# A change to a kernel

A Trainium2 kernel in Tile. Each change is traced through the code before it is run; then its result is given, and at the end why.

## The inputs

From the reference program:

~~~python
D_MODEL = 1024
BATCH = 1
SEQ = 2048
DEPTH = 1
CTX_LEN = 256
GRID_W = 64
RET_HEADS = 4
RET_DK = 128
RET_DV = 128
RET_CHUNK = 128
RET_W = RET_HEADS * RET_DV
RET_SCALE = RET_DK ** -0.5
ATT_HEADS = 8
ATT_KV_HEADS = 2
ATT_GROUP = ATT_HEADS // ATT_KV_HEADS
ATT_HD = 64
ATT_W = ATT_HEADS * ATT_HD
ATT_SCALE = ATT_HD ** -0.5
Q_BLOCK = 128
MIX_W = RET_W + ATT_W
D_FF = 4 * D_MODEL
ROPE_BASE = 10000.0
EPS = 1e-6
RQ_OFF = 0
RK_OFF = RQ_OFF + RET_HEADS * RET_DK
RV_OFF = RK_OFF + RET_HEADS * RET_DK
RG_OFF = RV_OFF + RET_W
AQ_OFF = RG_OFF + RET_W
AK_OFF = AQ_OFF + ATT_W
AV_OFF = AK_OFF + ATT_KV_HEADS * ATT_HD
D_IN = AV_OFF + ATT_KV_HEADS * ATT_HD
SPLIT_IDX = [RK_OFF, RV_OFF, RG_OFF, AQ_OFF, AK_OFF, AV_OFF]
kernel_name = "hybrid_retention_gqa_dit_layer"
_drawn_inputs = setup_inputs
def setup_inputs(seed: int = 0) -> dict:
    key = jax.random.key(seed)
    ks = jax.random.split(key, 17)
    f32 = jnp.float32
    nrm = lambda k, shape, s: jax.random.normal(k, shape, f32) * s
    base_rate = -(5.0 + jnp.arange(RET_HEADS, dtype=f32)) * np.float32(np.log(2.0))
    return {
        "x": nrm(ks[0], (BATCH, SEQ, D_MODEL), 1.0),
        "c": nrm(ks[1], (BATCH, D_MODEL), 1.0),
        "ctx": nrm(ks[2], (BATCH, CTX_LEN, D_MODEL), 1.0),
        "c_ctx": nrm(ks[3], (D_MODEL,), 1.0),
        "w_mod": nrm(ks[4], (DEPTH, D_MODEL, 6 * D_MODEL), 0.01),
        "b_mod": nrm(ks[5], (DEPTH, 6 * D_MODEL), 0.02),
        "norm1_g": 1.0 + nrm(ks[6], (DEPTH, D_MODEL), 0.02),
        "norm2_g": 1.0 + nrm(ks[7], (DEPTH, D_MODEL), 0.02),
        "w_in": nrm(ks[8], (DEPTH, D_MODEL, D_IN), D_MODEL ** -0.5),
        "w_out": nrm(ks[9], (DEPTH, MIX_W, D_MODEL), MIX_W ** -0.5),
        "ret_log_rate": base_rate[None, None, :] + nrm(ks[10], (DEPTH, 2, RET_HEADS), 0.05),
        "ret_gn_g": 1.0 + nrm(ks[11], (DEPTH, RET_W), 0.02),
        "q_norm_g": 1.0 + nrm(ks[12], (DEPTH, ATT_HD), 0.02),
        "k_norm_g": 1.0 + nrm(ks[13], (DEPTH, ATT_HD), 0.02),
        "w_ff1": nrm(ks[14], (DEPTH, D_MODEL, D_FF), D_MODEL ** -0.5),
        "w_ff2": nrm(ks[15], (DEPTH, D_FF, D_MODEL), D_FF ** -0.5),
        "final_norm_g": 1.0 + nrm(ks[16], (D_MODEL,), 0.02),
    }
def setup_inputs(seed=0):
    import zlib
    import numpy as np
    out = dict(_drawn_inputs(seed))
    spreads = {}
    factors = {'ctx': 4.538,
     'c_ctx': 7.475,
     'norm1_g': 8.0,
     'norm2_g': 8.0,
     'ret_gn_g': 8.0,
     'q_norm_g': 8.0,
     'k_norm_g': 8.0,
     'final_norm_g': 2.86}
    for name, (base, spread) in spreads.items():
        noise = np.random.default_rng([zlib.crc32(name.encode()), seed]).standard_normal(out[name].shape)
        drawn = base * np.exp(spread * noise) if base else spread * noise
        out[name] = jnp.asarray(drawn.astype(out[name].dtype))
    for name, factor in factors.items():
        out[name] = (out[name] * factor).astype(out[name].dtype)
    return out
~~~

## The kernel

This version passes the check below. Parts that the changes do not touch are left out, as marked.

~~~python
import math
from contextlib import ExitStack
import numpy as np
import concourse.bass as bass
import concourse.tile as tile
from concourse import mybir
from concourse._compat import with_exitstack
from concourse.masks import make_identity
F32 = mybir.dt.float32
F32R = mybir.dt.float32r
F16 = mybir.dt.float16
BF16 = mybir.dt.bfloat16
# ... lines 13 to 15 left out
AX = mybir.AxisListType
PSUM = bass.MemoryType.PSUM
DRAM = bass.MemoryType.DRAM
P = 128
D = 1024
KT = D // P
SEQ = 2048
CTX = 256
NT = SEQ // P
# ... lines 25 to 28 left out
HD = 64
DFF = 4096
EPS = 1e-6
# ... lines 32 to 36 left out
C_RQ, C_RK, C_RV, C_RG, C_AQ, C_AKV = 0, 512, 1024, 1536, 2048, 2560
# ... lines 38 to 42 left out
def layer_kernel(ctx: ExitStack, tc: tile.TileContext, a: dict, out: bass.AP):
    nc = tc.nc
    mm = nc.tensor.matmul
    const = ctx.enter_context(tc.tile_pool(name="const", bufs=1, reuse_waits="tile"))
# ... lines 47 to 49 left out
    def split(hi, lo, src, eng=None):
        nc.scalar.activation(hi, src, AF.Copy)
        (eng or nc.vector).tensor_tensor(lo, src, f32(hi), op=ALU.subtract)
    def split16(hi, lo, src, eng=None):
        nc.scalar.activation(hi, src, AF.Copy)
        (eng or nc.vector).tensor_tensor(lo, src, hi, op=ALU.subtract)
    half = const.tile([P, 8], F32, name="half")
    nc.gpsimd.memset(half, -0.5)
    def rsqrt(pool, src, n, scale, tag):
        v, y = (pool.tile([P, 8], F32, name=f"r{x}_{tag}", tag=f"r{x}")[:, :n] for x in "vy")
        nc.gpsimd.tensor_scalar(v, src, scale, EPS, op0=ALU.mult, op1=ALU.add)
        nc.gpsimd.tensor_tensor(y, v, half[:, :n], op=ALU.pow)
        return y
    def scratch(name, n, shape, dtype=F32):
        return [dram.tile(shape, dtype, name=f"{name}{i}", tag=f"{name}{i}") for i in range(n)]
    rk_d = scratch("rk", NK, [P, 512])
    rv_d = scratch("rv", NK, [P, 512])
    rg_d = scratch("rg", NT, [P, 512])
    aq_d = scratch("aq", NT, [P, 2, 4, P], F16)
    qt_d = scratch("qt", NT, [P, 512])
    kt_d = scratch("kt", NT, [P, 512])
    av_d = dram.tile([P, 2, NK, HD], F32, name="av", tag="av")
    sf_d = scratch("sf", NT, [P, 512])
    vm_d = dram.tile([P], F32, name="vm", tag="vm")
    sm_d = dram.tile([P, 6], F32, name="smd", tag="smd")
# ... lines 75 to 81 stand in the diff
    s1 = const.tile([P, 2, KT], F32, name="s1")
    a2 = const.tile([P, KT], F32, name="a2")
    s2 = const.tile([P, KT], F32, name="s2")
# ... lines 85 to 91 stand in the diff
        nc.vector.tensor_scalar_max(x, x, 1e-15)
        nc.vector.tensor_single_scalar(x.bitcast(I32), x.bitcast(I32), 0x7F800000, op=ALU.bitwise_and)
    keep = ctx.enter_context(ExitStack())
    kp = keep.enter_context(tc.tile_pool(name="kp", bufs=1, reuse_waits="tile"))
    ks = kp.tile([P, 2, NK * P], F16, name="ks")
    wv = kp.tile([P, 2, NK, VW + 1], F16, name="wv")
# ... lines 98 to 101 left out
    class Group:
        def __init__(self, n, t, g):
            self.n, self.t, self.g = n, t, g
            self.p, self.hi, self.lo, self.s, self.m = {}, {}, {}, {}, {}
        def load(self, pool=None, tag="qr", bufs=4):
            self.qr = (pool or qp).tile([P, 2, 4, P], F16, name="qr", tag=tag, bufs=bufs)
# ... lines 108 to 124 left out
        def maximum(self, i):
            h, r = i // 9, i % 9
            m = self.m.pop(i)
            if r < 8:
                src, dst = m, self.nm[:, h, r // 4, r % 4 : r % 4 + 1]
            else:
                src, dst = m.rearrange("p (e k) -> p e k", e=2), self.nm[:, h, :, 4]
# ... lines 132 to 137 left out
        def turn(self):
# ... lines 139 to 143 left out
        def rows2(self):
            lo = self.qr[96:, 1]
# ... lines 146 to 156 left out
        def cast(self, j):
            hi = self.hi[j] = pp.tile([P, 2, 512], F16, name="phi", tag="phi")
            nc.scalar.activation(hi, self.p[j], AF.Copy)
        def low(self, j, i=None):
            if i in (None, 0):
                self.lo[j] = pp.tile([P, 2, 512], F16, name="plo", tag="plo")
            lo, p, hi = self.lo[j], self.p[j], self.hi[j]
# ... lines 164 to 167 left out
        def values(self, j):
# ... lines 169 to 172 left out
            hi, lo = self.hi.pop(j), self.lo.pop(j)
# ... lines 174 to 188 left out
        def combine(self, ats):
            if self.g == 0:
                ats[self.t] = room_tile("ma")
            at = ats[self.t][:, 4 * HD * self.g : 4 * HD * (self.g + 1)]
# ... lines 193 to 197 left out
    with ExitStack() as st:
        xp = st.enter_context(tc.tile_pool(name="xp", bufs=4, reuse_waits="tile"))
        tp = st.enter_context(tc.tile_pool(name="tp", bufs=2, reuse_waits="tile"))
        hp = st.enter_context(tc.tile_pool(name="hp", bufs=6, reuse_waits="tile"))
        wp = st.enter_context(tc.tile_pool(name="wp", bufs=6, reuse_waits="tile"))
        sg = st.enter_context(tc.tile_pool(name="sg", bufs=3, reuse_waits="tile"))
        op = st.enter_context(tc.tile_pool(name="op", bufs=2, reuse_waits="tile"))
        sm = st.enter_context(tc.tile_pool(name="sm", bufs=3, reuse_waits="tile"))
        one = st.enter_context(tc.tile_pool(name="one", bufs=1, reuse_waits="tile"))
        psM = st.enter_context(tc.tile_pool(name="psM", bufs=1, space=PSUM, reuse_waits="tile"))
        psT = st.enter_context(tc.tile_pool(name="psT", bufs=2, space=PSUM, reuse_waits="tile"))
        psO = st.enter_context(tc.tile_pool(name="psO", bufs=5, space=PSUM, reuse_waits="tile"))
# ... lines 210 to 226 left out
            def __init__(self, q, b):
                self.q, self.w = q, {}
                self.b = b[:, q % 2 * self.W : (q % 2 + 1) * self.W]
# ... lines 230 to 267 left out
            def add(i, k):
                w = x.pop((i, k))
                if k == 0:
                    x["acc"] = one.tile([P, 512], F32, name="macc", tag="mb")
                for r in range(2):
                    c, acc = cc[:, k + r, :1], x["acc"]
                    if k + r == 0:
                        nc.vector.tensor_scalar_mul(acc, w[:, r], c)
                    else:
                        nc.vector.scalar_tensor_tensor(acc, w[:, r], c, acc, op0=ALU.mult, op1=ALU.add)
                if (i, k) != (1, KT - 2):
                    load(*((i, k + 2) if k + 2 < KT else (1, 0)))
# ... lines 280 to 282 left out
                    x["ps"] = psM.tile([P, 512], F32, name="mps", tag="mps")
# ... lines 284 to 314 left out
            ss = sm.tile([P, k], F32, name="ss", tag=f"ss{k}", bufs=2)
# ... lines 316 to 319 left out
                junk = tp.tile([P, D], BF16, name="junk", tag="junk", bufs=1)
# ... lines 321 to 356 left out
            hi = wp.tile([P, 2, 512], F32R, name="whi", tag="whi")
            lo = wp.tile([P, 2, 512], F32R, name="wlo", tag="wlo")
# ... lines 359 to 362 left out
        g2 = one.tile([P, 2, 2, HD], F32, name="g2")
# ... lines 364 to 380 left out
            t1 = op.tile([P, 512], F32, name="t1", tag="t1")
            t2 = op.tile([P, 512], F32, name="t2", tag="t2")
# ... lines 383 to 409 left out
        later = []
        def post(col, kind, i, ps):
# ... lines 412 to 419 left out
                y = op.tile([P, 512], F32, name="ys", tag="ys")
# ... lines 421 to 446 left out
                y = op.tile([P, 512], F32, name="ys", tag="ys")
# ... lines 448 to 457 left out
                y = op.tile([P, 512], F32, name="ys", tag="ys")
# ... lines 459 to 472 left out
            else:
# ... lines 474 to 489 left out
                def turn(kn=kn):
# ... lines 491 to 495 left out
        def value_parts():
# ... lines 497 to 513 left out
            def scale():
# ... lines 515 to 539 left out
        def ff_scales():
            x = {}
            def spread():
                w = xp.tile([P, D], F32, name="fs", tag="x", bufs=6)
# ... lines 544 to 558 left out
            def scales():
                b = x["b"] = sm.tile([P, 16], F32, name="fsb", tag="fsb", bufs=1)
                nc.vector.tensor_reduce(
                    b[:, 10:16], x["m"].rearrange("p (q a) -> p a q", a=6), axis=AX.X, op=ALU.max
                )
                nc.vector.tensor_copy(b[:, :4], b[:, 10:14])
                w1, w2, ma, ms, h, c = (b[:, i : i + 1] for i in range(6))
                nc.vector.scalar_tensor_tensor(h, ma, 32.0, ms, op0=ALU.mult, op1=ALU.add)
                nc.vector.tensor_scalar_mul(h, h, 1.001)
                nc.vector.tensor_tensor(c, ma, ms, op=ALU.add)
                nc.vector.scalar_tensor_tensor(c, w1, 1025.0, c, op0=ALU.mult, op1=ALU.mult)
                for v in (w1, w2, h, c):
                    binade(v)
                nc.vector.reciprocal(b[:, 6:7], h)
                nc.vector.tensor_scalar_mul(b[:, 6:7], b[:, 6:7], 4096.0)
                for v in (a2, s2):
                    nc.vector.tensor_scalar_mul(v, v, b[:, 6:7])
                nc.vector.reciprocal(sc1, w1)
                nc.vector.tensor_scalar_mul(sc1, sc1, 4096.0)
                nc.vector.reciprocal(b[:, 7:8], c)
# ... lines 579 to 593 stand in the diff
                nc.vector.tensor_reduce(m, g, axis=AX.X, op=ALU.max, apply_absolute_value=True)
                for v in (w, y, m):
                    binade(v)
                nc.vector.tensor_scalar_mul(y, y, 2.0**-10)
                nc.vector.tensor_tensor(gns[:, 0:1], y, y, op=ALU.mult)
# ... lines 599 to 602 left out
                nc.vector.reciprocal(t, sco)
                for i, v in enumerate((y, inv)):
                    h = xp.tile([P, D], F32, name="fh", tag="x", bufs=6)
                    nc.vector.tensor_scalar(h, g, t, v, op0=ALU.mult, op1=ALU.mult)
                    nc.sync.dma_start(g1_d[i].unsqueeze(0), h[:1])
            return [spread, scales, output_scales]
        def decay_tables():
            x = {}
            def load():
                x["rel"] = xp.tile([P, 4, P], F32, name="rel", tag="x", bufs=6)
                nc.sync.dma_start(x["rel"], a["rel"])
                w = x["w"] = xp.tile([P, D], F32, name="dw", tag="x", bufs=6)
                nc.sync.dma_start(w[:, :8], a["ret_log_rate"][0].rearrange("a b -> (a b)").partition_broadcast(P))
                nc.sync.dma_start(w[:, 8:10], a["pos"])
            def rates():
                w = x["w"]
                lr, u, w1, ln, z, zz, lg, big = (w[:, 8 * i : 8 * i + 8] for i in (0, 2, 3, 4, 5, 6, 7, 8))
# ... lines 620 to 648 left out
            def rest():
# ... lines 650 to 667 left out
        def products(ps, h, w, width, ks):
            hi, lo = h
            for k in ks:
                wh, wl = (x[:, k % 2, :width] for x in w[k // 2])
# ... lines 672 to 674 left out
        def start():
# ... lines 676 to 678 left out
            pairs = [load_x(G[i : i + 2]) for i in range(0, len(G), 2)]
            hs, w, begun, raw = new_h(G), [], {}, []
# ... lines 681 to 720 left out
        hs, w, begun = start()
# ... lines 722 to 779 left out
        for fn in later:
            fn()
    attn = ctx.enter_context(ExitStack())
    side = ctx.enter_context(ExitStack())
    def pool(stack, name, bufs=1, **kw):
        return stack.enter_context(tc.tile_pool(name=name, bufs=bufs, reuse_waits="tile", **kw))
# ... lines 786 to 791 left out
    sm = pool(side, "sm2", 3, side="right")
    xp = pool(side, "wx", 2, side="right")
    banks = ctx.enter_context(ExitStack())
# ... lines 795 to 810 left out
    def bank(i, shape=(P, 4, P)):
        return psX.tile(list(shape), F32, name=f"bank{i}", tag=f"bank{i}")
    events = {}
    def on(k, phase, fn, *args):
        events.setdefault((k, phase), []).append((fn, args))
    def run(k, phase):
        for fn, args in events.pop((k, phase), ()):
# ... lines 818 to 823 left out
        while what not in settled:
            link()
    def rsqrt_chain(src, n, scale, tag, chain=chain, eps=EPS):
        v, y = (sm.tile([P, n], F32, name=f"c{x}_{tag}", tag=f"c{x}_{tag}") for x in "vy")
        chain.append(lambda: nc.gpsimd.tensor_scalar(v, src, scale, eps, op0=ALU.mult, op1=ALU.add))
        chain.append(lambda: nc.gpsimd.tensor_tensor(y, v, half[:, :n], op=ALU.pow))
        return y
# ... lines 831 to 868 left out
    def room_tile(tag, dtype=F32, shape=(P, 512)):
        return rp.tile(list(shape), dtype, name=tag, tag=tag, bufs=BUFS.get(tag, 1))
# ... lines 871 to 911 left out
            nc.vector.tensor_tensor(new("at", c), x.pop(("ps", c)), dT, op=ALU.mult)
# ... lines 913 to 944 left out
            nc.gpsimd.tensor_tensor(o, o, x["gate", c], op=ALU.mult)
# ... lines 946 to 988 left out
    rest = []
    def rest_steps(n):
        for _ in range(min(n, len(rest))):
            fn, *args = rest.pop(0)
            fn(*args)
# ... lines 994 to 998 left out
        def fetch(k, n):
            w = xp.tile([P, 2, 512], F32, name="wos", tag="xr", bufs=3)
            src = a["w_out"][0, k * P : (k + 2) * P, n * 512 : (n + 1) * 512]
            nc.sync.dma_start(w, src.rearrange("(k p) n -> p k n", p=P))
            w_[k, n], w_[k + 1, n] = w[:, 0], w[:, 1]
        def gate(k, n):
            g = w_["g", k // 4][:, n * 512 : (n + 1) * 512]
            nc.gpsimd.tensor_tensor(w_[k, n], w_[k, n], g, op=ALU.mult)
        def part(k, n, i):
            c = slice(n * 512, (n + 1) * 512)
            if i == 0:
                nc.scalar.activation(wo[:, k, 0, c], w_[k, n], AF.Copy)
            else:
                nc.vector.tensor_tensor(wo[:, k, 1, c], w_[k, n], wo[:, k, 0, c], op=ALU.subtract)
# ... lines 1013 to 1023 left out
    def output_tile(t, k, last):
# ... lines 1025 to 1032 left out
                nc.tensor.transpose(y["ps"][:, q], src[:, q * P : (q + 1) * P], ident)
        def part(w, i):
            y[w, i] = room_tile(w + "hl"[i], F16, (P, 4, P))
            if i == 0:
                nc.scalar.activation(y[w, 0], y["ps"], AF.Copy)
            else:
                nc.vector.tensor_tensor(y[w, 1], y["ps"], y[w, 0], op=ALU.subtract)
        def product(n, k):
# ... lines 1041 to 1043 left out
            hi, lo = y[w, 0][:, k % 4], y[w, 1][:, k % 4]
            wh, wl = (wo[:, k, i, n * 512 : (n + 1) * 512] for i in range(2))
# ... lines 1046 to 1048 left out
        def add(n):
            c = slice(n * 512, (n + 1) * 512)
            xc = y["x"][:, c]
            nc.vector.scalar_tensor_tensor(xc, y["acc", n], sco, xc, op0=ALU.mult, op1=ALU.add)
        def square(n):
            if n == 0:
                y["ss"] = sm.tile([P, 2], F32, name="ss", tag="ss")
            c = slice(n * 512, (n + 1) * 512)
            junk = xp.tile([P, 512], F32, name="junk", tag="u")
            nc.scalar.activation(junk, y["x"][:, c], AF.Square, accum_out=y["ss"][:, n : n + 1])
        def store_x():
            nc.sync.dma_start(x1_d[t], y["x"])
        def root():
            ss = y["ss"]
# ... lines 1063 to 1071 left out
                nc.tensor.transpose(y["ps"][:, i], y["x"][:, (4 * q + i) * P : (4 * q + i + 1) * P], ident)
# ... lines 1073 to 1075 left out
            nc.vector.tensor_tensor(u, y["ps"], bc(a2[:, s].unsqueeze(2), [P, 4, P]), op=ALU.mult)
# ... lines 1077 to 1092 left out
        for j, at in enumerate(places):
# ... lines 1094 to 1096 left out
        made = k + places[15] + 1
# ... lines 1098 to 1100 left out
        on(made + 1, "late", root)
        on(made + 4, "late", norm)
        if last:
            for q in range(2):
                rest.extend([(f, q) for f in (transpose_x, modulate, shift_, store_h)])
            return made, made + 5
        for q in range(2):
            at = k + (31 if t == 1 else 27) + q
            on(at, "pe", transpose_x, q)
            on(at + 1, "early", modulate, q)
            on(at + 1, "late", shift_, q)
            on(at + 2, "dma", store_h, q)
        return made, at + 3
    halves = [list(range(NT - 1, NT // 2 - 1, -1)), list(range(NT // 2 - 1, -1, -1))]
    def h_pair(hf, j):
        x = {}
        def fetch(g):
            w = xp.tile([P, KT, P], F32, name="hb", tag="hb", bufs=2)
            nc.sync.dma_start(w, h2_d[halves[hf][j + 4 * g]])
            x[f"b1{g + 1}"], x[f"b2{g + 1}"] = w[:, :4], w[:, 4:]
        def add(to, p, q, at=None):
# ... lines 1122 to 1141 stand in the diff
    done = attention()
    retention(24)
    output_weights(44)
    for n, t in enumerate(range(NT - 1, -1, -1)):
        made_at, last = output_tile(t, R0 + 43 + RF * n, n == NT - 1)
        if t in halves[0][4:]:
# ... lines 1148 to 1342 stand in the diff
                run(k, phase)
# ... lines 1344 to 1437 stand in the diff
    def freqs(n):
        return (np.float32(10000.0) ** (-np.arange(n, dtype=f) / f(n))).astype(f)
    ang = (t[:, None] * freqs(64)).astype(f)
    c, s = np.cos(ang).astype(f), np.sin(ang).astype(f)
    ret = np.stack([np.concatenate([c, c], 1), np.concatenate([-s, s], 1)], 1)
    row = np.repeat(np.arange(SEQ // 64, dtype=f), 64)
    col = np.tile(np.arange(64, dtype=f), SEQ // 64)
# ... lines 1445 to 1482 left out
~~~

## The check

Each version is built for the chip and then run in the instruction-level simulator with its race detector on. The run must end, and the outputs must be finite and agree with the reference within bounds. A version can fail by a data race, a semaphore race, a deadlock, NaN or inf, wrong values, a read of memory that it has not written, or a refusal by the build. The simulator fills memory that was never written with NaN and refuses most reads of bytes that still belong to an earlier tile. Tile gives a tile its slot at its first write; tiles of one tag take their slots in the order in which the code first writes them, while other ready work may be reordered; a deadlock over slots is found when the kernel is built. The race detector takes semaphore waits and drains, with what follows from them, as order. Queue order serves between TensorE's matmuls and transposes, except in the row-tile case below; on another engine it does not order a compute instruction's write after an earlier compute instruction's read, whatever the distance. It also counts as data races, when nothing orders them, two engines on one PSUM bank and 32-partition quadrant, reads included; two matmuls from different row tiles of one tiling mode into one bank and quadrant; and two Pool instructions in which different Q7 cores both read or both write the same 16 partitions, the cores being counted from each operand's start partition. A wait on an engine's compute instruction covers its earlier compute instructions. Most reads of SBUF or PSUM bytes last written under another tensor's name are refused, padding included.

## Change 1, to the kernel above

~~~diff
--- before.py
+++ after.py
@@ -75,7 +75,9 @@
     g1_d = [dram.tile([D], F32, name=f"g1d{i}", tag=f"g1d{i}") for i in range(2)]
     h2_d = scratch("h2", NT, [P, KT, P])
     x1_d = scratch("x1", NT, [P, D])
-    hf_d = [scratch(f"hf{i}", 7, [P, 2, 4, 512], F16) for i in range(2)]
+    hf_d = scratch("hf", 7, [P, 2, 4, 512], F16)
+    u_d = [scratch(f"u{i}", 2, [4, P, 4, 4, P]) for i in range(4)]
+    wf_d = [scratch(f"wf{i}", 7, [P, 4, 2, 512], F16) for i in range(4)]
     gs_d = dram.tile([D], F32, name="gs", tag="gs")
     gate_d = [dram.tile([D], F32, name=f"gate{r}", tag=f"gate{r}") for r in range(2)]
     a1 = const.tile([P, 2, KT], F32, name="a1")
@@ -85,7 +87,7 @@
     wmx = const.tile([P, 88], F32, name="wmx")
     sc1 = const.tile([P, 1], F32, name="sc1")
     scu = const.tile([P, 1], F32, name="scu")
-    sc2 = const.tile([P, 1], F32, name="sc2")
+    scw = const.tile([P, 1], F32, name="scw")
     gns = const.tile([P, 2], F32, name="gns")
     sco = const.tile([P, 1], F32, name="sco")
     def binade(x):
@@ -579,15 +581,13 @@
                 nc.vector.tensor_scalar_mul(b[:, 7:8], b[:, 7:8], 64.0)
                 nc.vector.tensor_tensor(scu, h, w1, op=ALU.mult)
                 nc.vector.scalar_tensor_tensor(scu, scu, 2.0**-24, b[:, 7:8], op0=ALU.mult, op1=ALU.mult)
-                g, m = x["g", 1], b[:, 8:9]
-                nc.vector.tensor_reduce(m, g, axis=AX.X, op=ALU.max, apply_absolute_value=True)
-                binade(m)
-                nc.vector.scalar_tensor_tensor(w2, m, 2.0, w2, op0=ALU.mult, op1=ALU.mult)
-                nc.vector.reciprocal(m, w2)
-                nc.vector.tensor_scalar(g, g, m, 8192.0, op0=ALU.mult, op1=ALU.mult)
+                nc.vector.reciprocal(scw, w2)
+                nc.vector.tensor_scalar_mul(scw, scw, 4096.0)
+                g, t = x["g", 1], b[:, 8:9]
+                nc.vector.tensor_tensor(t, c, c, op=ALU.mult)
+                nc.vector.tensor_scalar_mul(t, t, 2.0**-24)
+                nc.vector.tensor_scalar(g, g, t, w2, op0=ALU.mult, op1=ALU.mult)
                 nc.sync.dma_start(gs_d.unsqueeze(0), g[:1])
-                nc.vector.tensor_tensor(sc2, c, c, op=ALU.mult)
-                nc.vector.scalar_tensor_tensor(sc2, sc2, 2.0**-25, w2, op0=ALU.mult, op1=ALU.mult)
             def output_scales():
                 b, g = x["b"], x["g", 0]
                 w, y, m, t = (b[:, i : i + 1] for i in (14, 15, 8, 9))
@@ -1122,20 +1122,24 @@
             x[to] = x[at] if at else xp.tile([P, 4, P], F32, name="hs", tag="hu", bufs=3)
             nc.gpsimd.tensor_tensor(x[to], x[p], x[q], op=ALU.subtract)
         def form(i, w):
+            if hf == 1:
+                f = hs[1, i][:, :, :, j * P : (j + 1) * P]
+                split16(f[:, 0], f[:, 1], x[w], nc.gpsimd if i % 2 else nc.vector)
+                return
             f = xp.tile([P, 2, 4, P], F16, name="hp", tag="hp", bufs=2)
             split16(f[:, 0], f[:, 1], x[w], nc.gpsimd)
             x["made"] = i, f
         def store():
             if "made" in x:
                 i, f = x.pop("made")
-                nc.sync.dma_start(hf_d[hf][i][:, :, :, j * P : (j + 1) * P], f)
+                nc.sync.dma_start(hf_d[i][:, :, :, j * P : (j + 1) * P], f)
         steps = [(fetch, 0), (fetch, 1), (add, "t1", "b12", "b11"), (form, 0, "b11"), (add, "t2", "b22", "t1")]
         steps += [(form, 5, "t1"), (add, "t3", "b22", "b12", "b12"), (form, 1, "t2"), (add, "t4", "b21", "t2", "t1")]
         steps += [(form, 3, "b21"), (form, 2, "t3"), (form, 6, "b22"), (form, 4, "t4")]
         def step(fn, *at):
             store()
             fn(*at)
-        return [lambda at=at: step(*at) for at in steps] + [store]
+        return [lambda at=at: step(*at) for at in steps] + [store] * (hf == 0)
     for i in range(3):
         on(18 + i, "begin", more_keys, 0, i)
         on(26 + 4 * i, "late", more_keys, 1, i)
@@ -1148,195 +1152,354 @@
             for i, step in enumerate(h_pair(0, 11 - t)):
                 on(last + (2 + i if i < 2 else 4 + 2 * i), "dma" if i < 2 else "late", step)
     FB = 256
-    NF = FB // P
     NB = DFF // FB
-    NM = NT // 2
-    ff = {}
+    AHEAD = 6
+    ITEMS = [(b, (0,)) for b in range(AHEAD)] + [(b, (0, 1)) for b in range(AHEAD, NB)]
+    ITEMS += [(b, (1,)) for b in range(AHEAD)]
+    PLACE = {b % NB: ((b - AHEAD) // 4, (b - AHEAD) % 4) for b in range(AHEAD, AHEAD + NB)}
+    ff = {"job": 0}
     early_ff = ctx.enter_context(ExitStack())
     late_ff = ctx.enter_context(ExitStack())
+    class Ring:
+        def __init__(self, *slots):
+            self.slots, self.n = [], 0
+            for slot in slots:
+                self.extend(*slot)
+        def extend(self, pool, tag, n):
+            self.slots += [(pool, tag, n)] * n
+            self.n = 0
+        def tile(self, shape, dtype, name):
+            pool, tag, n = self.slots[self.n % len(self.slots)]
+            self.n += 1
+            return pool.tile(list(shape), dtype, name=name, tag=tag, bufs=n)
+    hs = {}
     def open_early():
         attn.close()
         keep.close()
-        ff["h"] = pool(early_ff, "fh", 7)
-        ff["w1"] = pool(early_ff, "fw", 7)
-        ff["r"] = pool(early_ff, "fr")
-        ff["ps1"] = pool(early_ff, "fp1", 4, space=PSUM)
+        ff["h"] = [pool(early_ff, "fh0", 7)]
+        ff["w"] = Ring((pool(early_ff, "fw"), "w", 7))
+        ff["r"] = Ring((pool(early_ff, "fr"), "r", 6))
+        ff["ps"] = Ring((pool(early_ff, "fp1", space=PSUM), "p", 4))
     def open_late():
         room.close()
-        ff["w2"] = pool(late_ff, "fw2", 4, side="right")
-        ff["s"] = pool(late_ff, "fs", 4, side="right")
-        ff["up"] = pool(late_ff, "fq", 6, side="right")
-        ff["a"] = pool(late_ff, "fa", 8, side="right")
-        ff["x"] = pool(late_ff, "fx", 1, side="right")
+        ff["h"].append(pool(late_ff, "fh1", 7, side="right"))
+        ff["w"].extend(pool(late_ff, "fw2", side="right"), "w", 3)
+        ff["r"].extend(pool(late_ff, "fr2", side="right"), "r", 5)
+        ff["ps"].extend(pool(late_ff, "fp2", space=PSUM), "p", 2)
         ff["sm"] = pool(late_ff, "fsm", 2, side="right")
-        ff["ps2"] = [pool(late_ff, "fp2", 2, space=PSUM)]
         one = pool(late_ff, "f1", 1, side="right")
         ff["g2"] = one.tile([P, D], F32, name="g2b")
         nc.sync.dma_start(ff["g2"], gs_d.partition_broadcast(P))
         ff["fg"] = one.tile([P, D], F32, name="fgb")
         nc.sync.dma_start(ff["fg"], a["final_norm_g"].partition_broadcast(P))
-    raw1, w1, w2, hs = {}, {}, {}, {}
-    def fetch_w1(b):
-        f0 = b % NB * FB
+        for i in range(7):
+            hs[1, i] = ff["h"][1].tile([P, 2, 4, 512], F16, name="hf", tag="hf")
+    raw1, w1 = {}, {}
+    def fetch_w1(n):
+        if n >= len(ITEMS):
+            return
+        f0 = ITEMS[n][0] * FB
         for i in range(2):
             w = xp.tile([P, D], F32, name="w1r", tag="xr", bufs=3).rearrange("p (k n) -> p k n", k=4)
             src = a["w_ff1"][0, i * 512 : (i + 1) * 512, f0 : f0 + FB]
             nc.sync.dma_start(w, src.rearrange("(k p) n -> p k n", p=P))
             for j in range(2):
-                raw1[b, f"a{j + 1}{i + 1}"] = w[:, :, j * P : (j + 1) * P]
-    def sum_w1(b, to, x, y, op):
-        s = raw1[b, to] = xp.tile([P, 4, P], F32, name="w1s", tag="w1s", bufs=4)
-        nc.gpsimd.tensor_tensor(s, raw1[b, x], raw1[b, y], op=op)
+                raw1[n, f"a{j + 1}{i + 1}"] = w[:, :, j * P : (j + 1) * P]
+    def sum_w1(n, to, x, y, op):
+        if n < len(ITEMS):
+            s = raw1[n, to] = xp.tile([P, 4, P], F32, name="w1s", tag="w1s", bufs=4)
+            nc.gpsimd.tensor_tensor(s, raw1[n, x], raw1[n, y], op=op)
     SUMS1 = [("s1", "a21", "a22", ALU.add), ("s2", "s1", "a11", ALU.subtract)]
     SUMS1 += [("s3", "a11", "a21", ALU.subtract), ("s4", "a12", "s2", ALU.subtract)]
     FORMS1 = ["a11", "s2", "s3", "a12", "a22", "s1", "s4"]
-    def form_w1(b, i):
-        w = w1[b, i] = ff["w1"].tile([P, 2, 4, P], F16, name="w1f", tag="w1f")
-        src = raw1[b, FORMS1[i]]
-        nc.scalar.activation(w[:, 0], src, AF.Copy, scale=sc1)
-        nc.vector.scalar_tensor_tensor(w[:, 1], src, sc1, w[:, 0], op0=ALU.mult, op1=ALU.subtract)
-    queue2 = [(b, i, n) for b in range(2 * NB) for i in range(NF) for n in range(2)]
-    fetched, made = [], []
-    first2 = {}
-    def fetch_first():
-        for i in range(NF):
-            first2[i] = xp.tile([P, D], F32, name="w2r", tag="hb", bufs=2)
-            nc.sync.dma_start(first2[i], a["w_ff2"][0, i * P : (i + 1) * P, :])
-        for n in range(2):
-            first2["g", n] = xp.tile([P, 512], F32, name="g2h", tag="hu", bufs=3)
-            nc.sync.dma_start(first2["g", n], gs_d[n * 512 : (n + 1) * 512].partition_broadcast(P))
-    def gate_first(i, n):
-        w = first2[i][:, n * 512 : (n + 1) * 512]
-        nc.gpsimd.tensor_tensor(w, w, first2["g", n], op=ALU.mult)
-    def fetch_w2():
-        if len(fetched) < 2 * NF:
-            fetched.append(None)
-        elif len(fetched) < len(queue2):
-            b, i, n = queue2[len(fetched)]
-            f0 = b % NB * FB
-            w = ff["s"].tile([P, 512], F32, name="ws", tag="ws")
-            c = slice(n * 512, (n + 1) * 512)
-            nc.sync.dma_start(w, a["w_ff2"][0, f0 + i * P : f0 + (i + 1) * P, c])
-            fetched.append(w)
-    def make_w2(ahead=2):
-        if len(made) == len(queue2):
-            return
-        while len(fetched) < min(len(made) + 1 + ahead, len(queue2)):
-            fetch_w2()
-        b, i, n = queue2[len(made)]
-        c = slice(n * 512, (n + 1) * 512)
-        w = fetched[len(made)] if b else first2[i][:, c]
-        made.append(None)
-        if n == 0:
-            w2[b, i] = [ff["w2"].tile([P, D], F16, name=f"w2{x}", tag=f"w2{x}") for x in ("hi", "lo")]
-        hi, lo = w2[b, i]
-        if b:
-            nc.gpsimd.tensor_tensor(w, w, ff["g2"][:, c], op=ALU.mult)
-        split16(hi[:, c], lo[:, c], w)
-    def fetch_h(hf, i):
-        h = hs[i] = ff["h"].tile([P, 2, 4, 512], F16, name="hf", tag="hf")
-        nc.sync.dma_start(h, hf_d[hf][i])
-    us, pu = {}, {}
-    accs = []
-    def up_part(b, i, k):
+    def form_w1(n, i):
+        if n < len(ITEMS):
+            w = w1[n, i] = ff["w"].tile([P, 2, 4, P], F16, "w1f")
+            src = raw1.pop((n, FORMS1[i])) if i > 2 else raw1[n, FORMS1[i]]
+            nc.scalar.activation(w[:, 0], src, AF.Copy, scale=sc1)
+            nc.vector.scalar_tensor_tensor(w[:, 1], src, sc1, w[:, 0], op0=ALU.mult, op1=ALU.subtract)
+    def fetch_h(i):
+        h = hs[0, i] = ff["h"][0].tile([P, 2, 4, 512], F16, name="hf", tag="hf")
+        nc.sync.dma_start(h, hf_d[i])
+    pu = {}
+    stores = []
+    def up_part(n, i, hf, k):
         if k == 0:
-            pu[i] = ff["ps1"].tile([P, 512], F32, name="pu", tag="pu")
-        whi, wlo = (w1[b, i][:, x, k] for x in range(2))
-        hi, lo = (hs[i][:, x, k] for x in range(2))
-        mm(pu[i], whi, hi, start=k == 0, stop=False)
-        mm(pu[i], whi, lo, start=False, stop=False)
-        mm(pu[i], wlo, hi, start=False, stop=k == 3)
-    def new_r(name):
-        return ff["r"].tile([P, 512], F32, name=name, tag="v" if name == "v" else "r", bufs=1 if name == "v" else 5)
-    rs = {}
-    def relu(f, tg):
-        r = rs[f, tg]
-        nc.scalar.activation(r, r, AF.Relu, scale=scu)
-        nc.gpsimd.tensor_tensor(r, r, r, op=ALU.mult)
-    def up_split(f, tg):
-        us[f, tg] = [ff["up"].tile([P, 512], F16, name=f"u{x}", tag=f"u{x}") for x in ("hi", "lo")]
-        split16(*us[f, tg], rs.pop((f, tg)))
-    def up_out(i):
-        ps = pu.pop(i)
+            pu[hf, i] = ff["ps"].tile([P, 512], F32, "pu")
+        whi, wlo = (w1[n, i][:, x, k] for x in range(2))
+        hi, lo = (hs[hf, i][:, x, k] for x in range(2))
+        mm(pu[hf, i], whi, hi, start=k == 0, stop=False)
+        mm(pu[hf, i], whi, lo, start=False, stop=False)
+        mm(pu[hf, i], wlo, hi, start=False, stop=k == 3)
+    def up_out(n, i, hf):
+        ps = pu.pop((hf, i))
+        def new_r():
+            return ff["r"].tile([P, 512], F32, "r")
         def add(to, x):
             nc.vector.tensor_tensor(to, ps, x, op=ALU.add)
             return to
+        def done(r, f, tg):
+            nc.scalar.activation(r, r, AF.Relu, scale=scu)
+            nc.gpsimd.tensor_tensor(r, r, r, op=ALU.mult)
+            stores.append((ff["job"], ITEMS[n][0], hf, 2 * tg + f, r))
         if i == 0:
-            pu["v"] = new_r("v")
-            nc.scalar.activation(pu["v"], ps, AF.Copy)
+            pu[hf, "v"] = new_r()
+            nc.scalar.activation(pu[hf, "v"], ps, AF.Copy)
         elif i == 1:
-            pu["q"] = add(new_r("q"), pu["v"])
+            pu[hf, "q"] = add(new_r(), pu[hf, "v"])
         elif i == 2:
-            rs[1, 0] = add(new_r("w"), pu["q"])
+            pu[hf, "w"] = add(new_r(), pu[hf, "q"])
         elif i == 3:
-            rs[0, 0] = add(new_r("r"), pu["v"])
-            relu(0, 0)
+            done(add(new_r(), pu[hf, "v"]), 0, 0)
         elif i == 4:
-            pu["w"] = rs[1, 0]
-            rs[1, 0] = add(new_r("r"), pu["w"])
-            relu(1, 0)
+            done(add(new_r(), pu[hf, "w"]), 1, 0)
         elif i == 5:
-            rs[1, 1] = add(pu["w"], pu["w"])
-            relu(1, 1)
-            add(pu["q"], pu["q"])
+            done(add(pu[hf, "w"], pu[hf, "w"]), 1, 1)
+            add(pu[hf, "q"], pu[hf, "q"])
         elif i == 6:
-            rs[0, 1] = add(pu["q"], pu["q"])
-            relu(0, 1)
-    SPLIT_AFTER = {4: (0, 0), 5: (1, 0), 7: (1, 1), 10: (0, 1)}
-    FORMS_AT = [(0, 0), (1, 0), (3, 0), (5, 0)]
-    def down(b, m, n, acc):
-        c = slice(n * 512, (n + 1) * 512)
-        ps = ff["ps2"][(2 * m + n) // 2 % len(ff["ps2"])].tile([P, 512], F32, name="pd", tag="pd")
-        for f in range(NF):
-            uh, ul = (x[:, m % 4 * P : (m % 4 + 1) * P] for x in us[b, f, m // 4])
-            wh, wl = (x[:, c] for x in w2[b, f])
-            mm(ps, uh, wh, start=f == 0, stop=False)
-            mm(ps, uh, wl, start=False, stop=False)
-            mm(ps, ul, wh, start=False, stop=f == NF - 1)
-        nc.vector.scalar_tensor_tensor(acc[:, c], ps, sc2, acc[:, c], op0=ALU.mult, op1=ALU.add)
-    def load_acc(t):
-        acc = ff["a"].tile([P, D], F32, name="acc", tag="acc")
-        nc.sync.dma_start(acc, x1_d[t])
-        return acc
-    def square(acc, ss):
-        junk = ff["x"].tile([P, D], BF16, name="junk", tag="junk")
-        nc.scalar.activation(junk[:, : acc.shape[1]], acc, AF.Square, accum_out=ss)
-    def finish(t, acc, r, spread=False, c=slice(0, D)):
-        def whole():
-            nc.vector.scalar_tensor_tensor(acc[:, c], acc[:, c], r, ff["fg"][:, c], op0=ALU.mult, op1=ALU.mult)
-        def part():
-            nc.scalar.activation(acc[:, c], acc[:, c], AF.Copy, scale=r)
-            nc.gpsimd.tensor_tensor(acc[:, c], acc[:, c], ff["fg"][:, c], op=ALU.mult)
+            done(add(pu[hf, "q"], pu[hf, "q"]), 0, 1)
+    def store_u():
+        _, b, hf, blk, r = stores.pop(0)
+        rd, slot = PLACE[b]
+        dst = u_d[rd][hf][:, :, blk, slot].rearrange("q p t -> p q t")
+        nc.sync.dma_start(dst, r.rearrange("p (q t) -> p q t", q=4))
+    def w2_steps(b):
+        x = {}
+        rd, slot = PLACE[b]
+        def fetch(f):
+            w = xp.tile([P, D], F32, name="w2r", tag="hb", bufs=2)
+            nc.sync.dma_start(w, a["w_ff2"][0, b * FB + f * P : b * FB + (f + 1) * P, :])
+            x[f"b{f + 1}1"], x[f"b{f + 1}2"] = w[:, :512], w[:, 512:]
+        def add(to, p, q, at=None):
+            x[to] = x[at] if at else xp.tile([P, 512], F32, name="w2s", tag="hu", bufs=3)
+            nc.gpsimd.tensor_tensor(x[to], x[p], x[q], op=ALU.subtract)
+        def form(i, w):
+            f = xp.tile([P, 2, 512], F16, name="w2f", tag="hp", bufs=2)
+            nc.scalar.activation(f[:, 0], x[w], AF.Copy, scale=scw)
+            nc.vector.scalar_tensor_tensor(f[:, 1], x[w], scw, f[:, 0], op0=ALU.mult, op1=ALU.subtract)
+            x["made"] = i, f
         def store():
-            nc.sync.dma_start(out[0, t * P : (t + 1) * P, c], acc[:, c])
-        return [part if spread else whole, store]
+            if "made" in x:
+                i, f = x.pop("made")
+                nc.sync.dma_start(wf_d[rd][i][:, slot], f)
+        steps = [(add, "t1", "b12", "b11"), (form, 0, "b11"), (add, "t2", "b22", "t1")]
+        steps += [(form, 5, "t1"), (add, "t3", "b22", "b12", "b12"), (form, 2, "t2"), (add, "t4", "b21", "t2", "t1")]
+        steps += [(form, 1, "b21"), (form, 3, "t3"), (form, 6, "b22"), (form, 4, "t4")]
+        def step(fn, *at):
+            store()
+            fn(*at)
+        return [lambda f=f: fetch(f) for f in range(2)] + [lambda at=at: step(*at) for at in steps] + [store]
     def prelude(k0):
         on(k0 - 8, "dma", fetch_w1, 0)
         on(k0 - 2, "late", sum_w1, 0, *SUMS1[0])
         on(k0 - 1, "late", sum_w1, 0, *SUMS1[1])
         on(k0, "begin", open_early)
         for i in range(7):
-            on(k0 + i // 2, "dma", fetch_h, 0, i)
+            on(k0 + i // 2, "dma", fetch_h, i)
             on(k0 + 2 + 2 * i, "late", form_w1, 0, i)
         on(k0, "late", sum_w1, 0, *SUMS1[2])
         on(k0 + 3, "late", sum_w1, 0, *SUMS1[3])
         on(k0 + 16, "dma", fetch_w1, 1)
-        on(k0 + 18, "dma", fetch_first)
-        for i in range(NF):
-            for n in range(2):
-                on(k0 + 27 + 2 * i + n, "late", gate_first, i, n)
         for i in range(4):
             for k in range(4):
-                on(k0 + 14 + 4 * i + k, "pe", up_part, 0, i, k)
-            on(k0 + 17 + 4 * i, "late", up_out, i)
-            on(k0 + 24 + 2 * i, "late", sum_w1, 1, *SUMS1[i])
-    def up_split_of(b, f, tg):
-        up_split(f, tg)
-        us[b, f, tg] = us.pop((f, tg))
+                on(k0 + 14 + 4 * i + k, "pe", up_part, 0, i, 0, k)
+            on(k0 + 17 + 4 * i, "late", up_out, 0, i, 0)
+            on(k0 + 20 + 2 * i, "late", sum_w1, 1, *SUMS1[i])
+            on(k0 + 22 + 3 * i, "late", form_w1, 1, i)
     on(made_at + 1, "begin", open_late)
     prelude(done)
     PHASES = ("begin", "scores", "piece", "maximum", "early", "exp", "cast", "low", "chain", "pe", "values")
     PHASES += ("late", "dma")
+    def up_jobs():
+        pairs = [step for j in range(4) for step in h_pair(1, j)]
+        later = [step for b in PLACE for step in w2_steps(b)]
+        owed = 0.0
+        for n, (b, halves_) in enumerate(ITEMS):
+            both = len(halves_) == 2
+            if 1 in halves_:
+                rest_steps(len(rest))
+                while pairs:
+                    pairs.pop(0)()
+            last0 = max(m for m, (_, h) in enumerate(ITEMS) if 0 in h)
+            for i in range(4 if n == 0 else 0, 7):
+                for hf in halves_:
+                    for k in range(4):
+                        up_part(n, i, hf, k)
+                    ff["job"] += 1
+                    while stores and stores[0][0] < ff["job"] - 1:
+                        store_u()
+                    if hf == halves_[-1]:
+                        if n > 0 and i < 4:
+                            sum_w1(n + 1, *SUMS1[i])
+                        if n > 0 or i > 3:
+                            form_w1(n + 1, i)
+                        if i == 4:
+                            fetch_w1(n + 2)
+                    up_out(n, i, hf)
+                    if rest:
+                        rest_steps(2)
+                    elif pairs:
+                        pairs.pop(0)()
+                        if pairs and i % 2:
+                            pairs.pop(0)()
+                    elif later and n > AHEAD - 1:
+                        owed += 1.25
+                        while later and owed >= 1:
+                            owed -= 1
+                            later.pop(0)()
+                    if n == last0 + 1:
+                        fetch_w2(0, i)
+                    if n == len(ITEMS) - 1:
+                        prepare(0, i - 1)
+            if n == len(ITEMS) - 2:
+                for blk in RAW:
+                    fetch_u(0, blk)
+                fetch_y(0)
+        while later:
+            later.pop(0)()
+        while stores:
+            store_u()
+        prepare(0, 6)
+    PAIRS = [(rd, hf, q) for rd in range(4) for hf in range(2) for q in range(4)]
+    RAW = (2, 3, 0, 1)
+    NAMES = ("a11", "a12", "a21", "a22")
+    FORMS2 = ("a11", "a12", "s2", "s3", "a22", "s1", "s4")
+    w2, uf, raw2, ys = {}, {}, {}, {}
+    rings = {}
+    def fetch_w2(rd, i):
+        w = w2[rd, i] = ff["h"][rd % 2].tile([P, 4, 2, 512], F16, name="w2", tag="hf")
+        nc.sync.dma_start(w, wf_d[rd][i])
+    def fetch_u(p, blk):
+        if p < len(PAIRS):
+            rd, hf, q = PAIRS[p]
+            if "raw" not in rings:
+                rings["raw"] = Ring((xp, "w1s", 4), (xp, "hu", 3))
+                rings["sum"] = Ring((xp, "hp", 2), (xp, "u", 2))
+                rings["y"] = Ring((xp, "xr", 3), (xp, "hb", 2))
+            w = raw2[p, NAMES[blk]] = rings["raw"].tile([P, 4, P], F32, "ur")
+            nc.sync.dma_start(w, u_d[rd][hf][q, :, blk])
+    def tiles_of(p):
+        _, hf, q = PAIRS[p]
+        return halves[hf][q], halves[hf][q + 4]
+    def fetch_y(p):
+        if p < len(PAIRS):
+            for g, t in enumerate(tiles_of(p)):
+                y = ys[p, g] = rings["y"].tile([P, D], F32, "y")
+                nc.sync.dma_start(y, x1_d[t])
+    def sum_u(p, to, x, y, op, at=None):
+        s = raw2[p, to] = raw2[p, at] if at else rings["sum"].tile([P, 4, P], F32, "us")
+        nc.gpsimd.tensor_tensor(s, raw2[p, x], raw2[p, y], op=op)
+    def prepare(p, i):
+        if p >= len(PAIRS) or i < 0:
+            return
+        if i == 0:
+            sum_u(p, "s1", "a21", "a22", ALU.add)
+            sum_u(p, "s2", "s1", "a11", ALU.subtract)
+        if i == 1:
+            sum_u(p, "s3", "a11", "a21", ALU.subtract, "a21")
+        if i == 3:
+            sum_u(p, "s4", "a12", "s2", ALU.subtract, "s2")
+        u = uf[p, i] = ff["w"].tile([P, 2, 4, P], F16, "uf")
+        split16(u[:, 0], u[:, 1], raw2[p, FORMS2[i]])
+    def down(p, i):
+        rd = PAIRS[p][0]
+        ps = pu[i] = ff["ps"].tile([P, 512], F32, "pd")
+        u, w = uf.pop((p, i)), w2[rd, i]
+        for b in range(4):
+            mm(ps, u[:, 0, b], w[:, b, 0], start=b == 0, stop=False)
+            mm(ps, u[:, 0, b], w[:, b, 1], start=False, stop=False)
+            mm(ps, u[:, 1, b], w[:, b, 0], start=False, stop=b == 3)
+    xs_ = {}
+    gates = []
+    def down_out(p, i):
+        ps = pu.pop(i)
+        def add(x, to=None):
+            to = to if to is not None else ff["r"].tile([P, 512], F32, "d")
+            nc.vector.tensor_tensor(to, ps, xs_[x], op=ALU.add)
+            return to
+        if i == 0:
+            xs_["x"] = ff["r"].tile([P, 512], F32, "d")
+            nc.scalar.activation(xs_["x"], ps, AF.Copy)
+        elif i == 1:
+            gates.append((p, 0, 0, add("x")))
+        elif i == 2:
+            xs_["u2"] = add("x")
+        elif i == 3:
+            xs_["u3"] = add("u2")
+        elif i == 4:
+            gates.append((p, 1, 0, add("u3")))
+        elif i == 5:
+            gates.append((p, 1, 1, add("u3", xs_["u3"])))
+            add("u2", xs_["u2"])
+        elif i == 6:
+            gates.append((p, 0, 1, add("u2", xs_["u2"])))
+    sums = {}
+    def gate(fast=False):
+        p, g, n, c = gates.pop(0)
+        s = slice(n * 512, (n + 1) * 512)
+        y = ys[p, g][:, s]
+        eng = nc.vector if fast else nc.gpsimd
+        eng.tensor_tensor(c, c, ff["g2"][:, s], op=ALU.mult)
+        eng.tensor_tensor(y, y, c, op=ALU.add)
+        if PAIRS[p][0] < 3:
+            if (g, n) in ((1, 1), (0, 1)):
+                written.append((p, g))
+            return
+        if n == 0:
+            sums[p, g] = ff["sm"].tile([P, 2], F32, name="ss", tag=f"ss{g}")
+        junk = xp.tile([P, 512], F32, name="junk", tag="u", bufs=2)
+        nc.scalar.activation(junk, y, AF.Square, accum_out=sums[p, g][:, n : n + 1])
+        if n == 1:
+            ending(p, g)
+    written = []
+    def write():
+        p, g = written.pop(0)
+        nc.sync.dma_start(x1_d[tiles_of(p)[g]], ys.pop((p, g)))
+    def ending(p, g):
+        ss, y, t = sums.pop((p, g)), ys.pop((p, g)), tiles_of(p)[g]
+        rest.append((lambda: nc.vector.tensor_tensor(ss[:, :1], ss[:, :1], ss[:, 1:], op=ALU.add),))
+        steps = []
+        r = rsqrt_chain(ss[:, :1], 1, 1.0 / D, "e", steps)
+        rest.extend((step,) for step in steps)
+        def whole(c):
+            nc.vector.scalar_tensor_tensor(y[:, c], y[:, c], r, ff["fg"][:, c], op0=ALU.mult, op1=ALU.mult)
+        def store(c):
+            nc.sync.dma_start(out[0, t * P : (t + 1) * P, c], y[:, c])
+        if p == len(PAIRS) - 1:
+            for i in range(2):
+                c = slice(i * 512, (i + 1) * 512)
+                rest.extend([(whole, c), (store, c)])
+        else:
+            c = slice(0, D)
+            rest.extend([(whole, c), (lambda: None,), (store, c)])
+    def down_jobs():
+        for i in range(7):
+            fetch_w2(1, i)
+        for blk in RAW:
+            fetch_u(1, blk)
+        for p, (rd, hf, q) in enumerate(PAIRS):
+            final = p == len(PAIRS) - 1
+            for i in range(7):
+                down(p, i)
+                prepare(p + 1, i)
+                if i in (2, 3, 4, 5):
+                    fetch_u(p + 2, RAW[i - 2])
+                if i == 3:
+                    fetch_y(p + 1)
+                rest_steps(2)
+                while gates and not final:
+                    gate()
+                down_out(p, i)
+                if final:
+                    while gates:
+                        gate(i > 4)
+                if written and i in (1, 2):
+                    write()
+                if (hf, q) == (1, 3) and rd in (0, 1):
+                    fetch_w2(rd + 2, i)
+        while gates:
+            gate(True)
+        rest_steps(len(rest))
     with tc.manual_schedule():
         for k in range(min(events)[0], max(made_at + 1, last) + 1):
             for phase in PHASES:
@@ -1344,94 +1507,8 @@
                 if phase in ("maximum", "low", "late"):
                     link()
         assert not events and not chain
-        def roots(ss, ms):
-            steps = []
-            r = rsqrt_chain(ss[:, ms[0] : ms[-1] + 1], len(ms), 1.0 / D, f"e{len(ms)}", steps)
-            rest.extend((step,) for step in steps)
-            return {m: r[:, i : i + 1] for i, m in enumerate(ms)}
-        def ending(ss, ms):
-            r = roots(ss, ms)
-            def fetch(m):
-                accs[m] = load_acc(halves[1][m])
-            for m in ms:
-                rest.extend((step,) for step in finish(halves[0][m], accs[m], r[m]))
-            rest.extend((lambda: None,) for _ in range(4))
-            rest.extend((fetch, m) for m in ms)
-        def last_ending(ss, m):
-            if m == NM - 1:
-                nc.vector.tensor_tensor(ss[:, m : m + 1], ss[:, m : m + 1], ss[:, m + 1 :], op=ALU.add)
-            ms = {2: range(3), 4: (3, 4), 6: (5, 6), 7: (7,)}[m]
-            r = roots(ss, ms)
-            how = [(i, i == 4, slice(0, D)) for i in ms]
-            c = [slice(i * D // 2, (i + 1) * D // 2) for i in range(2)]
-            if m >= NM - 2:
-                how = [*how[:-1], (m, m < NM - 1, c[0]), (m, False, c[1])]
-            steps = [finish(halves[1][i], accs[i], r[i], spread, c) for i, spread, c in how]
-            rest.extend((step,) for steps in zip(*steps) for step in steps)
-        pairs = [step for j in range(4) for step in h_pair(1, j)]
-        LATE = (6, 7)
-        for i in range(4 * NF):
-            fetch_w2()
-        for b in range(2 * NB):
-            turn, final = b == NB - 1, b == 2 * NB - 1
-            if turn or final:
-                ss = ff["sm"].tile([P, NM + 1], F32, name="ss", tag="ss")
-            jobs = [("up", i) for i in range(7) if b or i > 3]
-            if b:
-                jobs += [("down", b - 1, m, n) for m in LATE for n in range(2)]
-            jobs += [("down", b, m, n) for m in range(NM) for n in range(2) if final or m not in LATE]
-            for i, (what, *at) in enumerate(jobs, 0 if b else 4):
-                if what == "up":
-                    for k in range(4):
-                        up_part(b, i, k)
-                    if b < 2 * NB - 1:
-                        if i < 4:
-                            sum_w1(b + 1, *SUMS1[i])
-                        if i < 3 or b == 0:
-                            form_w1(b + 1, i if b else i - 4)
-                    up_out(i)
-                    if i in SPLIT_AFTER:
-                        up_split_of(b, *SPLIT_AFTER[i])
-                    if b == 0:
-                        accs.extend(load_acc(t) for t in halves[0][2 * i - 8 : 2 * i - 6])
-                        for _ in range(2 if i == 4 else 1):
-                            make_w2(0)
-                    if turn:
-                        fetch_h(1, i)
-                    rest_steps(len(rest) if final else 4 if b else (0, 2, 2)[i - 4])
-                    continue
-                bb, m, n = at
-                if b == 0 and i == 7:
-                    accs.extend(load_acc(t) for t in halves[0][6:])
-                down(bb, m, n, accs[m])
-                if i in SPLIT_AFTER:
-                    up_split_of(b, *SPLIT_AFTER[i])
-                if final and m == NM - 1 and bb == b:
-                    square(accs[m][:, n * 512 : (n + 1) * 512], ss[:, m + n : m + n + 1])
-                if b < 2 * NB - 1 and (m, n) in FORMS_AT and bb == b:
-                    form_w1(b + 1, FORMS_AT.index((m, n)) + 3)
-                if bb == b and (m, n) == (2, 0) and b < 2 * NB - 2:
-                    fetch_w1(b + 2)
-                rest_steps((6 if m <= 5 else 2) if final else 3 if b else 1)
-                if pairs and b and n == 0:
-                    pairs.pop(0)()
-                if n == 1 and (b == NB and bb < b or turn and bb == b):
-                    square(accs[m], ss[:, m : m + 1])
-                    if m % 2:
-                        ending(ss, (m - 1, m))
-                if n == 0 or bb < b:
-                    continue
-                if m in (1, 2, 3, 4):
-                    make_w2()
-                if final and m < NM - 1:
-                    square(accs[m], ss[:, m : m + 1])
-                if final and m in (2, 4, 6, 7):
-                    last_ending(ss, m)
-            if b == 0:
-                banks.close()
-                ff["ps2"].append(pool(late_ff, "fp3", 2, space=PSUM))
-        assert not pairs
-        rest_steps(len(rest))
+        up_jobs()
+        down_jobs()
 def _constants():
     f = np.float32
     t = np.arange(SEQ, dtype=f)
~~~

### Trace

1. The hunks in order.
 - DRAM scratch: `hf_d` shrinks to one half; `u_d` [4,P,4,4,P] and `wf_d` [P,4,2,512] F16 appear.
 - `sc2` becomes `scw`.
 - Scales: `scw = 4096/w2`; the gate is multiplied by c²·2^-24·w2.
 - `h_pair`: half 1 forms straight into SBUF tiles `hs[1, i]`.
 - FFN body: `Ring`s over pools `fw/fw2`, `fr/fr2` and `fp1/fp2`; a new prelude; `up_jobs`; Strassen-like `down_jobs`. xp tags `xr`, `hb`, `hu`, `hp`, `w1s` and `u` are shared between phases.
 - The tail of the manual schedule becomes `up_jobs(); down_jobs()`.

2. Scales. Is the arithmetic consistent? Up products carry 2^24/(h·w1), and `scu` turns them into pre·64/c. `binade` floors to a power of two, so the scaled pre-activation is at most 128 and its square at most 16384. The u sums s1, s2, s4 reach at most twice that, since u is non-negative: 32768, inside fp16. W2 is below 8192 after `scw`, and t4 has four terms: 32768. The output factor is c²/4096 · w2/4096 = c²·w2·2^-24, which is what `t` and `w2` put into `g`. Both pointer scalars are F32, so the operand is legal.

3. Algebra of the down pass. `FORMS2` pairs a11·b11, a12·b21, s2·t2, s3·t3, a22·(b21−t2), s1·t1 and s4·b22. `down_out` gives C11 = P0+P1, U2 = P0+P2, U3 = U2+P3, C21 = U3+P4, C22 = U3+P5, C12 = U2+P5+P6. These match Winograd's scheme. Block index `2 * tg + f` names a(tg+1)(f+1) as in `NAMES`. The in-place s3 over a21 follows s1's read, and s4 over s2 follows the split of s2 at i == 2.

4. Half 1's h. Can `h2_d` be read before tile 0's `store_h`? `rest` holds those 8 steps and `if rest: rest_steps(2) elif pairs` drains them first, so program order is write, then read. At n = 6 the `while pairs` loop finishes all columns of `hs[1, i]` before `up_part(..., 1, k)`.

5. Ring `r`, 11 slots. A two-half item first writes ten tiles: v0 v1 q0 q1 w0 w1, then four results. The next item's q1 is tile 13 and takes the place of tile 2 (q0). q0 finishes at job J (i=6, hf 0) and its store is emitted at J+2, the next item's first job. Tile 13 comes at J+5, so the slot has been freed by then. Single-half items need only five.

6. Rings `w` and `ps`. With 10 slots, form (n+1, i) displaces (n, i−3), already multiplied. At the extension, form (1,4) into `fw` needs w1[0,4], read just before by `up_part(0, 4, ...)`. PSUM holds 4 + 2 banks beside the still-open `banks`; the old code had the same 6 at that time, and its extra two came only after `banks.close()`.

7. `xr`: `fetch_w1(n + 2)` at i == 4 follows `form_w1(n + 1, 4)`, the last reader of the raw halves. `w1s`: s1 for n+1 comes at item n, i = 0, and item n's forms ended at item n−1.

8. `fetch_w2(0, i)` at n = 16 takes `fh0` slots whose `hs[0, i]` were last read at n = 15. Round 0 of `wf_d` needs 4 blocks of 14 steps, 56; by the end of n = 15 there are 140 jobs · 1.25 = 175 steps. Written in time.

9. Is `later` finished before the down pass begins to borrow its tags? Each `w2_steps` list is 2 fetches + 11 steps + 1 store = 14, and 16 blocks make 224. Two-half items n = 6..15 give 140 jobs; n = 16..20 give 35. After n = 20: floor(175 · 1.25) = 218, with 0.75 owed. So six steps remain for n = 21, positions 8 to 13 of the last block (b = 5): add t4, form 1, form 3, form 6, form 4, store.

10. At the end of n = 20, `fetch_u(0, blk)` takes four `w1s` slots and `fetch_y(0)` two `xr` slots; both are free. The still-live t1, t2 in `hu` are untouched. No trouble here.

11. Job n = 21, i = 0: owed 2.0, so add t4 and form 1 run; `prepare(0, -1)` returns. Job i = 1: owed 1.25, so form 3 runs after storing form 1; its own `f` waits in `x["made"]`. In the same job `prepare(0, 0)` then runs. `rings["sum"] = Ring((xp, "hp", 2), (xp, "u", 2))` starts at 0, so s1 and s2 both go to tag `hp`, which has two slots.

12. Tag `hp` in order of first write: form 1, form 3, s1, s2, form 6, form 4. s1 takes form 1's slot. s2 needs form 3's slot, but the reader of that tile, `nc.sync.dma_start(wf_d[rd][i][:, slot], f)`, is only emitted by step form 6 at i = 2, after s2.

13. Could that store merely run ahead? Suppose it does. Form 6 at i = 2 then needs a third `hp` slot. s1 is last read by `split16` in `prepare(0, 5)` at i = 6; s2, as s4, by `prepare(0, 6)` after the loop. The first write of form 6 is `nc.scalar.activation(f[:, 0], ...)`, and the release of s1 includes a later `nc.scalar.activation` of `split16`. On the Scalar queue, strict FIFO by the Trainium skill's tensor-engine page, the earlier waits on the later. Under `tc.manual_schedule()` the order is the one traced, so nothing breaks the cycle.

14. Remaining places. The new event at k0+31 lies one past the old last; `assert not events` depends on left-out `R0`, `RF` and `attention()`. Late SBUF grows about 2 KiB (79872 to 81920 bytes); the total cannot be formed. `down_jobs` alone uses `hp` and `u` in turn without forms, four sum slots for two per pair, so it closes.

15. Weighing: the values look right and the rings for `w`, `r` and `ps` close. The first fault is the `hp` slot at n = 21, i = 1, certain from the counts if the manual order is kept. The build should find a deadlock over slots. The residual doubt is whether the scheduler may hoist the store and the later splits.

Verdict before the run: it deadlocks (chance of passing: 13 in 100).

### Result

The version deadlocked.

~~~text
DeadlockException: Deadlock detected!
Tile w2f_26108 (needed by I-26109, InstActivation from kernel.py::1278) is waiting for a slot of tag 'hp' of pool 'wx' (bufs=2); all of that tag's slots are held by us_26085, us_26087.
If the tiles on a line above must be live at the same time, raise bufs= for their tag or give some of them another tag.
  line 1556, in kernel: with tile.TileContext(nc, schedule_with_timeline_sim=True) as tc:
~~~

## Trying a fix

Steps 11 to 13 found it: `w2f_26108` is form 6; `us_26085` and `us_26087` are s1 and s2, holding both `hp` slots. The six leftover steps must run before n = 21. Round 3 repeats the slip: `junk` meets odd pairs' sums in `u`; `fetch_y` precedes the stores releasing its slots.

~~~diff
--- before.py
+++ after.py
@@ -1353,4 +1353,6 @@
                         prepare(0, i - 1)
             if n == len(ITEMS) - 2:
+                while later:
+                    later.pop(0)()
                 for blk in RAW:
                     fetch_u(0, blk)
@@ -1448,6 +1450,5 @@
         if n == 0:
             sums[p, g] = ff["sm"].tile([P, 2], F32, name="ss", tag=f"ss{g}")
-        junk = xp.tile([P, 512], F32, name="junk", tag="u", bufs=2)
-        nc.scalar.activation(junk, y, AF.Square, accum_out=sums[p, g][:, n : n + 1])
+        nc.scalar.activation(c, y, AF.Square, accum_out=sums[p, g][:, n : n + 1])
         if n == 1:
             ending(p, g)
@@ -1485,5 +1486,5 @@
                 if i in (2, 3, 4, 5):
                     fetch_u(p + 2, RAW[i - 2])
-                if i == 3:
+                if i == (3 if rd < 3 else 6):
                     fetch_y(p + 1)
                 rest_steps(2)
~~~

Draining `later` at the end of n = 20 leaves `hp` to the sums alone. In round 3 the square overwrites `c`, dead once added into `y`, so `u` serves only sums. An ending's six steps for g = 0 finish at i = 5, before the moved fetch at i = 6. No bytes are added. Values and the unseen space total remain untested, so a later fault is possible, but the recounted rings close. Chance of passing: 77 in 100.

The patched version passed the check.

The pass confirms that the three edits together suffice for the check; no run tested one alone, and nothing ran on a chip. The patch cures the deadlock. Besides moving the six steps and the fetch, it keeps each slot of `c` in ring `r` until the square has been written there. It gives up the pacing of six steps and the earlier `fetch_y` in round 3. "must run before n = 21" is too strong: a tag of their own for the sums would also part them from the forms.

## Why change 1 failed

A held slot frees only after its tile's last reader, and Scalar's queue is strict FIFO by the Trainium skill's page on the tensor engine, in the order traced under `tc.manual_schedule()`, so a first write there cannot wait for a tile whose last readers include a later Scalar instruction. The kernel before change 1 also wrote `hp` forms, but no Winograd sums borrowed that tag.

Round 3 has the same shape twice, by recount; no run reported either. For p = 24, `junk` is first written at i = 2, while pair 25's sums hold both `u` slots until later splits.

The other is on the `sync` queue. At p = 27, i = 3, `fetch_y(28)` needs two slots. The tiles of pair 27 and y[26, 0] are live, and the ring sends y[28, 1] to `xr`, whose three slots are then y[26, 0], y[27, 1] and y[28, 0]. The store that frees y[26, 0] comes at i = 5 on the same queue.

On a chip. The build stops while the instructions are being ordered, so no program exists and nothing reaches a chip.

The trace in hindsight. The forecast was right. Steps 9, 11, 12 and 13 decided it; recounted, 224, 175, 218, 0.75 and the six left-over steps all hold. Step 13's variant is what the build met, which settles step 15's doubt about hoisting. Step 15 is false at "the `hp` slot at n = 21, i = 1": s1 and s2 of that job got their slots, and the write that stuck is form 6 in job i = 2.

Step 14 is false at "four sum slots for two per pair, so it closes": in the last round `gate` also takes tag `u` for `junk`. The patched version takes no tile for that square.

The trace did not follow the ring `y` through round 3, where the endings store later than `write` did in the earlier rounds.

Step 14's remark on `R0`, `RF` and `attention()` rested on left-out lines; the patched version passed with them unchanged.

To carry over. When a paced background list shares a pool tag with the next phase, multiply jobs by rate and compare with the list's length. If steps spill over, check whether a new tile must wait for tiles whose last readers come later on the same engine, or themselves wait for that new tile's write. Repeat the check for every tag and queue in the last round, where extra tiles and later stores appear.
